# Rescheduling of the first activation chunks, their row statistics, and the turn of the per-layer input inside the weight-unit loops

A Trainium2 kernel in raw Bass, reviewed for correctness before it was run.

## The reference

~~~python
import jax, jax.numpy as jnp
from jax import lax
import numpy as np
D_MODEL = 2048
BATCH = 1
SEQ = 256
DEPTH = 1
D_FF = 5632
PLE_DIM = 256
HGRN_WIDTH = D_MODEL // 2
HGRN_HEAD_DIM = 128
HGRN_HEADS = HGRN_WIDTH // HGRN_HEAD_DIM
CHUNK = 64
LRU_WIDTH = D_MODEL - HGRN_WIDTH
LRU_BLOCKS = 8
LRU_BLOCK_DIM = LRU_WIDTH // LRU_BLOCKS
CONV_WIDTH = 4
LRU_C = 8.0
EPS = 1e-6
IN_COLS = 4 * HGRN_WIDTH + 2 * LRU_WIDTH
kernel_name = "hymba_hgrn2_rglru_macaron_block"
def rmsnorm(x, g):
    xf = x.astype(jnp.float32)
    y = xf * lax.rsqrt(jnp.mean(xf * xf, axis=-1, keepdims=True) + EPS)
    return (y * g.astype(jnp.float32)).astype(x.dtype)
def swiglu(h, w_gate, w_up, w_down):
    return (jax.nn.silu(h @ w_gate) * (h @ w_up)) @ w_down
def hgrn2_chunkwise(q, k, v, logf):
    Bn, S, H, dk = q.shape
    dv = v.shape[-1]
    n = S // CHUNK
    def to_chunks(t):
        return t.reshape(Bn, n, CHUNK, H, t.shape[-1]).transpose(1, 0, 3, 2, 4)
    causal = jnp.tril(jnp.ones((CHUNK, CHUNK), dtype=bool))
    def step(state, inp):
        qc, kc, vc, lf = inp
        b = jnp.cumsum(lf, axis=2)
        o_inter = jnp.einsum('bhtk,bhkv->bhtv', qc * jnp.exp(b), state)
        diff = b[:, :, :, None, :] - b[:, :, None, :, :]
        decay = jnp.exp(jnp.where(causal[:, :, None], diff, -jnp.inf))
        scores = jnp.einsum('bhtk,bhtsk,bhsk->bhts', qc, decay, kc)
        o = o_inter + jnp.einsum('bhts,bhsv->bhtv', scores, vc)
        b_last = b[:, :, -1:, :]
        new_state = jnp.exp(b_last[:, :, 0, :])[..., None] * state + jnp.einsum(
            'bhsk,bhsv->bhkv', kc * jnp.exp(b_last - b), vc)
        return new_state, o
    s0 = jnp.zeros((Bn, H, dk, dv), jnp.float32)
    _, o = lax.scan(step, s0, (to_chunks(q), to_chunks(k), to_chunks(v), to_chunks(logf)))
    return o.transpose(1, 0, 3, 2, 4).reshape(Bn, S, H, dv)
def hgrn2_group(q, f_pre, i, g, lb, g_norm):
    Bn, S, _ = q.shape
    shp = (Bn, S, HGRN_HEADS, HGRN_HEAD_DIM)
    f = lb + (1.0 - lb) * jax.nn.sigmoid(f_pre.astype(jnp.float32))
    logf = jnp.log(f)
    k = 1.0 - f
    o = hgrn2_chunkwise(q.astype(jnp.float32).reshape(shp), k.reshape(shp),
                        i.astype(jnp.float32).reshape(shp), logf.reshape(shp))
    o = rmsnorm(o, g_norm) * jax.nn.silu(g.astype(jnp.float32).reshape(shp))
    return o.reshape(Bn, S, HGRN_WIDTH).astype(q.dtype)
def rglru_group(xb, gate, conv_w, conv_b, w_a, b_a, w_x, b_x, lam):
    Bn, S, _ = xb.shape
    xf = xb.astype(jnp.float32)
    xc = lax.conv_general_dilated(
        xf, conv_w.astype(jnp.float32)[:, None, :], window_strides=(1,),
        padding=[(CONV_WIDTH - 1, 0)], dimension_numbers=('NWC', 'WIO', 'NWC'),
        feature_group_count=LRU_WIDTH) + conv_b.astype(jnp.float32)
    xr = xc.reshape(Bn, S, LRU_BLOCKS, LRU_BLOCK_DIM)
    blk = (LRU_BLOCKS, LRU_BLOCK_DIM)
    r = jax.nn.sigmoid(jnp.einsum('bsnc,ncd->bsnd', xr, w_a.astype(jnp.float32))
                       + b_a.astype(jnp.float32).reshape(blk))
    ig = jax.nn.sigmoid(jnp.einsum('bsnc,ncd->bsnd', xr, w_x.astype(jnp.float32))
                        + b_x.astype(jnp.float32).reshape(blk))
    log_a = -LRU_C * r * jax.nn.softplus(-lam.astype(jnp.float32).reshape(blk))
    a = jnp.exp(log_a)
    u = jnp.sqrt(-jnp.expm1(2.0 * log_a)) * (ig * xr)
    def combine(c1, c2):
        a1, b1 = c1
        a2, b2 = c2
        return a1 * a2, a2 * b1 + b2
    _, h = lax.associative_scan(combine, (a, u), axis=1)
    y = h.reshape(Bn, S, LRU_WIDTH) * jax.nn.gelu(gate.astype(jnp.float32))
    return y.astype(xb.dtype)
def setup_inputs(seed: int = 0) -> dict:
    key = jax.random.key(seed)
    ks = jax.random.split(key, 32)
    f32 = jnp.float32
    def nrm(k, shape, fan_in):
        return jax.random.normal(k, shape, f32) * (fan_in ** -0.5)
    def gain(k, shape):
        return 1.0 + 0.05 * jax.random.normal(k, shape, f32)
    def small(k, shape):
        return 0.01 * jax.random.normal(k, shape, f32)
    a8 = jax.random.uniform(ks[20], (DEPTH, LRU_WIDTH), f32, 0.9, 0.999)
    a_base = a8 ** (1.0 / LRU_C)
    lam = jnp.log(a_base) - jnp.log1p(-a_base)
    return {
        "x": jax.random.normal(ks[0], (BATCH, SEQ, D_MODEL), f32),
        "p": jax.random.normal(ks[1], (DEPTH, BATCH, SEQ, PLE_DIM), f32),
        "ffn1_norm": gain(ks[2], (DEPTH, D_MODEL)),
        "ffn1_w_gate": nrm(ks[3], (DEPTH, D_MODEL, D_FF), D_MODEL),
        "ffn1_w_up": nrm(ks[4], (DEPTH, D_MODEL, D_FF), D_MODEL),
        "ffn1_w_down": nrm(ks[5], (DEPTH, D_FF, D_MODEL), D_FF),
        "mix_norm": gain(ks[6], (DEPTH, D_MODEL)),
        "w_in": nrm(ks[7], (DEPTH, D_MODEL, IN_COLS), D_MODEL),
        "hgrn_lower_bounds": 0.5 * jax.random.normal(ks[8], (DEPTH + 1, HGRN_WIDTH), f32),
        "hgrn_g_norm": gain(ks[9], (DEPTH, HGRN_HEAD_DIM)),
        "conv_w": nrm(ks[10], (DEPTH, CONV_WIDTH, LRU_WIDTH), CONV_WIDTH),
        "conv_b": small(ks[11], (DEPTH, LRU_WIDTH)),
        "lru_w_a": nrm(ks[12], (DEPTH, LRU_BLOCKS, LRU_BLOCK_DIM, LRU_BLOCK_DIM), LRU_BLOCK_DIM),
        "lru_b_a": small(ks[13], (DEPTH, LRU_WIDTH)),
        "lru_w_x": nrm(ks[14], (DEPTH, LRU_BLOCKS, LRU_BLOCK_DIM, LRU_BLOCK_DIM), LRU_BLOCK_DIM),
        "lru_b_x": small(ks[15], (DEPTH, LRU_WIDTH)),
        "lru_lambda": lam,
        "w_out": nrm(ks[16], (DEPTH, D_MODEL, D_MODEL), D_MODEL),
        "ffn2_norm": gain(ks[17], (DEPTH, D_MODEL)),
        "ffn2_w_gate": nrm(ks[18], (DEPTH, D_MODEL, D_FF), D_MODEL),
        "ffn2_w_up": nrm(ks[19], (DEPTH, D_MODEL, D_FF), D_MODEL),
        "ffn2_w_down": nrm(ks[21], (DEPTH, D_FF, D_MODEL), D_FF),
        "ple_norm": gain(ks[22], (DEPTH, D_MODEL)),
        "ple_w_gate": nrm(ks[23], (DEPTH, D_MODEL, D_MODEL), D_MODEL),
        "ple_b_gate": small(ks[24], (DEPTH, D_MODEL)),
        "ple_w_proj": nrm(ks[25], (DEPTH, PLE_DIM, D_MODEL), PLE_DIM),
        "final_norm": gain(ks[26], (D_MODEL,)),
    }
def reference(x, p, ffn1_norm, ffn1_w_gate, ffn1_w_up, ffn1_w_down, mix_norm, w_in,
              hgrn_lower_bounds, hgrn_g_norm, conv_w, conv_b, lru_w_a, lru_b_a, lru_w_x,
              lru_b_x, lru_lambda, w_out, ffn2_norm, ffn2_w_gate, ffn2_w_up, ffn2_w_down,
              ple_norm, ple_w_gate, ple_b_gate, ple_w_proj, final_norm):
    lb_all = jnp.cumsum(jax.nn.softmax(hgrn_lower_bounds.astype(jnp.float32), axis=0), axis=0)
    H1, H2, H3, H4 = HGRN_WIDTH, 2 * HGRN_WIDTH, 3 * HGRN_WIDTH, 4 * HGRN_WIDTH
    for l in range(DEPTH):
        h = rmsnorm(x, ffn1_norm[l])
        x = x + 0.5 * swiglu(h, ffn1_w_gate[l], ffn1_w_up[l], ffn1_w_down[l])
        h = rmsnorm(x, mix_norm[l])
        z = h @ w_in[l]
        o_hgrn = hgrn2_group(z[..., :H1], z[..., H1:H2], z[..., H2:H3], z[..., H3:H4],
                             lb_all[l], hgrn_g_norm[l])
        o_lru = rglru_group(z[..., H4:H4 + LRU_WIDTH], z[..., H4 + LRU_WIDTH:],
                            conv_w[l], conv_b[l], lru_w_a[l], lru_b_a[l],
                            lru_w_x[l], lru_b_x[l], lru_lambda[l])
        x = x + jnp.concatenate([o_hgrn, o_lru], axis=-1) @ w_out[l]
        h = rmsnorm(x, ffn2_norm[l])
        x = x + 0.5 * swiglu(h, ffn2_w_gate[l], ffn2_w_up[l], ffn2_w_down[l])
        h = rmsnorm(x, ple_norm[l])
        gate = jax.nn.sigmoid(h @ ple_w_gate[l] + ple_b_gate[l])
        x = x + gate * (p[l] @ ple_w_proj[l])
    return rmsnorm(x, final_norm)
_drawn_inputs = setup_inputs
def setup_inputs(seed=0):
    import zlib
    import numpy as np
    out = dict(_drawn_inputs(seed))
    spreads = {}
    factors = {'hgrn_g_norm': 2.868,
     'conv_b': 3.772,
     'lru_b_a': 64.0,
     'lru_b_x': 64.0,
     'ffn2_norm': 3.384,
     'ple_norm': 160.173,
     'ple_b_gate': 200.0}
    for name, (base, spread) in spreads.items():
        noise = np.random.default_rng([zlib.crc32(name.encode()), seed]).standard_normal(out[name].shape)
        drawn = base * np.exp(spread * noise) if base else spread * noise
        out[name] = __import__('jax').numpy.asarray(drawn.astype(out[name].dtype))
    for name, factor in factors.items():
        out[name] = (out[name] * factor).astype(out[name].dtype)
    return out
~~~

## The kernel before

This version passed the check below.

Parts that the change does not touch are left out, as marked.

~~~python
from contextlib import ExitStack
import concourse.bass as bass
from concourse import mybir
ALU = mybir.AluOpType
ACT = mybir.ActivationFunctionType
AX = mybir.AxisListType
F32 = mybir.dt.float32
F32R = mybir.dt.float32r
BF16 = mybir.dt.bfloat16
I16 = mybir.dt.int16
I32 = mybir.dt.int32
P = 128
TILES = 2
TOK = TILES * P
N = 512
UK = 2
RING = 4
EPS = 1e-6
LEVELS = [1, 2, 4, 8, 16, 32, 64]
SERIES = [15, 13, 11, 9, 7, 5, 3]
class Uses:
    def __init__(self, read):
# ... lines 23 to 30 left out
def block_kernel(nc, A, out):
    D = A["x"].shape[-1]
    FF = A["ffn1_w_gate"].shape[-1]
    PLE = A["p"].shape[-1]
    HW = A["hgrn_lower_bounds"].shape[-1]
    LW = A["conv_w"].shape[-1]
    CONV = A["conv_w"].shape[-2]
    KT = D // P
    XC = D // N
    CT = N // P
    UD = KT // UK
    CH = FF // N
    HALF = [(CH + 1) // 2, CH // 2]
    CHUNK0 = [0, HALF[0]]
    HEADS = HW // P
    NB = LW // P
# ... lines 47 to 54 left out
    DOWN = [HALF[h] * CT // UK for h in range(2)]
    OUT = [6, 2]
    FFN_UNITS = 2 * UD * CH + XC * sum(DOWN)
    U_IN = FFN_UNITS
    U_OUT = [U_IN + UD * 12, U_IN + UD * 12 + XC * OUT[0]]
    U_FFN = [0, U_OUT[1] + XC * OUT[1]]
    U_PROJ = U_FFN[1] + FFN_UNITS
    U_GATE = U_PROJ + XC
    UNITS = U_GATE + XC * UD
    MIX = U_FFN[1] - U_IN
# ... lines 65 to 67 left out
    Z = [("gate", 0, 4 * HW + LW), ("xb", 0, 4 * HW), ("gate", 1, 4 * HW + LW + N), ("xb", 1, 4 * HW + N)]
    for g in range(2):
        Z += [("f", g, HW + g * N), ("q", g, g * N), ("v", g, 2 * HW + g * N), ("g", g, 3 * HW + g * N)]
    TURNED = [ci for ci, z in enumerate(Z) if z[0] in ("gate", "xb", "f", "q")]
    OUT_KT = [list(range(HEADS, KT)) + list(range(4)), list(range(4, HEADS))]
    LRU0 = [16, 32]
    SCORE = {0: 61, 1: 64, 2: 73, 3: 76, 4: 87, 5: 90, 6: 99, 7: 102}
    O_AT = {h: u + 3 for h, u in SCORE.items()}
    Y_AT = {0: 74, 1: 84, 2: 100, 3: 110}
    B_AT, A_AT = {0: 55, 1: 67, 2: 79, 3: 93}, {0: 59, 1: 71, 2: 85, 3: 97}
    GATED_AT = {0: 72, 1: 83, 2: 99, 3: 109}
    with ExitStack() as ctx:
        def sb(name, shape, dt=F32):
            return ctx.enter_context(nc.sbuf_tensor(name, shape, dt))
        def sem(name):
            return ctx.enter_context(nc.semaphore(name))
        x = sb("x_res", [P, TILES, D])
        xt_hi, xt_lo = sb("xt_hi", [P, KT, TOK], F32R), sb("xt_lo", [P, KT, TOK], F32R)
        HT = HALF[0] * CT
        h_hi, h_lo = sb("h_hi", [P, HT, TOK], F32R), sb("h_lo", [P, HT, TOK], F32R)
        raw = sb("raw", [P, RING, UK, N])
        w_hi, w_lo = sb("w_hi", [P, RING, UK, N], F32R), sb("w_lo", [P, RING, UK, N], F32R)
# ... lines 90 to 113 left out
        ple_b, fin_g = mix[:, TILES * D:TILES * D + D], mix[:, TILES * D + D:TILES * D + 2 * D]
        p_sb = fT[:, 0:UK, :]
        PK = 20
        prm = zt[:, :, 0:P]
        acc = [ctx.enter_context(nc.psum_tensor(f"acc{i}", [P, TILES, N], F32)) for i in range(2)]
        tb = [ctx.enter_context(nc.psum_tensor(f"tb{i}", [P, UK, TOK], F32)) for i in range(2)]
        mm = ctx.enter_context(nc.psum_tensor("mm", [P, 2, N], F32))
        gain_in, params_in, x_in = sem("gain_in"), sem("params_in"), [sem(f"x_in{n}") for n in range(XC)]
        lru_w_in, late_in, out_done = sem("lru_w_in"), sem("late_in"), sem("out_done")
        raw_in = [sem(f"raw_in{s}") for s in range(RING)]
        hi_ready, lo_ready, unit_done = sem("hi_ready"), sem("lo_ready"), sem("unit_done")
        accs = Uses({"act": sem("acc_read_by_act"), "dve": sem("acc_read_by_dve")})
        turns = Uses({"act": sem("turn_read_by_act"), "dve": sem("turn_read_by_dve")})
        mids = Uses({"act": sem("mid_read_by_act"), "dve": sem("mid_read_by_dve")})
        turned, mid_done, turn_hi = sem("turned"), sem("mid_done"), sem("turn_hi")
        zeroed, consts = sem("zeroed"), sem("consts")
        exps_in, exps_out, lam_ready = sem("exps_in"), sem("exps_out"), sem("lam_ready")
        squared, ms_ready, rs_ready = sem("squared"), sem("ms_ready"), sem("rs_ready")
        conv_ready, ratio_ready, root_ready = sem("conv_ready"), sem("ratio_ready"), sem("root_ready")
        tanh_ready, decay_ready = sem("tanh_ready"), sem("decay_ready")
        lru_y, lru_hi, lru_out = sem("lru_y"), sem("lru_hi"), sem("lru_out")
        levels_ready = sem("levels_ready")
        oms_ready, ors_ready, gated = sem("oms_ready"), sem("ors_ready"), sem("gated")
        sig_ready, x_final, scaled = sem("sig_ready"), sem("x_final"), sem("scaled")
        last_done, last_pre = sem("last_done"), sem("last_pre")
        final_dve, final_act = sem("final_dve"), sem("final_act")
        own_dve, own_pool = sem("own_dve"), sem("own_pool")
        block = ctx.enter_context(nc.Block())
        X_LAST = {1: ("down", 0, 1), 2: ("out", 1), 3: ("down", 1, 1)}
        squares_made, squared_at = [0], {}
        hi_at = {}
        def wait_x_chunk(eng, nu, n):
            if nu == 0:
                eng.wait_ge(x_in[n], 16)
            elif nu == 4:
                eng.wait_ge(x_final, n + 1)
            else:
                eng.wait_ge(*accs.done(accs.at[(*X_LAST[nu], n)]))
        @block.tensor
        def _(pe):
            def wait_use(uses, index):
                if index >= 2:
                    pe.wait_ge(*uses.done(index - 2))
            def tile_products(slot, stat, kts, i, pair, first, last):
                hi, lo = stat
                o, col = acc[pair][:, i, :], slice(i * P, (i + 1) * P)
                for k, kt in enumerate(kts):
                    pe.matmul(o, hi[:, kt, col], w_hi[:, slot, k, :], start=first and k == 0, stop=False)
                    pe.matmul(o, hi[:, kt, col], w_lo[:, slot, k, :], start=False, stop=False)
                    m = pe.matmul(o, lo[:, kt, col], w_hi[:, slot, k, :], start=False, stop=last and k == UK - 1)
                return m
            def unit(u, slot, stat, kts, pair, first, last):
                pe.wait_ge(lo_ready, u + 1)
                for i in range(TILES):
                    m = tile_products(slot, stat, kts, i, pair, first, last)
                m.then_inc(unit_done, 1)
            XT, HH = (xt_hi, xt_lo), (h_hi, h_lo)
            def turn(index, pieces, free=None):
                if free is None:
                    wait_use(turns, index)
# ... lines 174 to 178 left out
            def turn_x(nu, n):
                wait_x_chunk(pe, nu, n)
                for h in range(2):
                    index = turns.add(("x", nu, n, h), "dve")
                    turn(index, [(tb[index % 2][:, e, i * P:(i + 1) * P],
                                  x[:, i, (CT * n + 2 * h + e) * P:(CT * n + 2 * h + e + 1) * P])
                                 for e in range(2) for i in range(TILES)])
            def wait_x(nu, kt):
                pe.wait_ge(*turns.done(turns.at["x", nu, kt // CT, kt % CT // 2]))
            def ffn(f):
                for half in range(2):
# ... lines 190 to 213 left out
                    with pe.Fori(0, nch - 1) as it:
                        for w in range(2):
                            s, v = accs.done(first_acc + w - 2)
                            pe.wait_ge(s, it + v)
                            for j in range(UD):
                                u = up + 2 * UD + w * UD + j
                                unit(it * (2 * UD) + u, u % RING, XT, range(UK * j, UK * j + UK), w,
                                     j == 0, j == UD - 1)
                                if w == 0 and j == 1:
                                    s, v = accs.done(accs.at["ffn_up", f, c0])
                                    pe.wait_ge(s, it + v)
                                    for h in range(2):
                                        s, v = turns.done(first_turn + h - 2)
                                        turn(first_turn + h,
                                             [(tb[(first_turn + h) % 2][:, e, i * P:(i + 1) * P],
                                               zt[:, i, (2 * h + e) * P:(2 * h + e + 1) * P])
                                              for e in range(2) for i in range(TILES)], free=(s, it * 2 + v))
                    for n in range(XC):
                        index = accs.add(("down", f, half, n), "dve")
                        wait_use(accs, index)
                        for j in range(DOWN[half]):
                            if n == 0 and j == 0:
                                pe.wait_ge(*turns.done(turns.at["a", f, c0 + nch - 2, 1]))
                            if n == 0 and j == DOWN[half] - 2:
                                pe.wait_ge(*turns.done(turns.at["a", f, c0 + nch - 1, 1]))
                            u = down + n * DOWN[half] + j
                            unit(u, u % RING, HH, range(UK * j, UK * j + UK), index % 2, j == 0,
                                 j == DOWN[half] - 1)
                            if j != 1:
                                continue
                            if n == 0:
                                pe.wait_ge(*accs.done(accs.at["ffn_up", f, c0 + nch - 1]))
                                for h in range(2):
                                    t = turns.add(("a", f, c0 + nch - 1, h), "dve")
                                    turn(t, [(tb[t % 2][:, e, i * P:(i + 1) * P],
                                              zt[:, i, (2 * h + e) * P:(2 * h + e + 1) * P])
                                             for e in range(2) for i in range(TILES)])
                            elif half == 1:
                                turn_x(2 * f + 1, n - 1)
                                if f == 1 and n == 1:
                                    pe.wait_ge(late_in, 48)
                                    t = turns.add(("p",), "dve")
                                    turn(t, [(tb[t % 2][:, e, i * P:(i + 1) * P],
                                              p_sb[:, i, e * P:(e + 1) * P])
                                             for e in range(2) for i in range(TILES)])
            def lru_products(h, pair):
                index = mids.add(("lru", h, pair), "act")
                if h == 0 and pair == 0:
                    pe.wait_ge(lru_w_in, 32)
                pe.wait_ge(*mids.done(index - 1))
                pe.wait_ge(conv_ready, CT * h + 2 * pair + 2)
                for w, wt in enumerate((wa_sb, wx_sb)):
                    for e in range(2):
                        b = 2 * pair + e
                        m = pe.matmul(mm[:, w, e * TOK:(e + 1) * TOK],
                                      wt[:, (CT * h + b) * P:(CT * h + b + 1) * P],
                                      xc[:, b * TOK:(b + 1) * TOK], start=True, stop=True)
                m.then_inc(mid_done, 1)
            def scores(head):
                s, e = head // 2, head % 2
                pe.wait_ge(*mids.done(mids.add(("score", head), "dve") - 1))
                pe.wait_ge(levels_ready, s + 1)
                def part_of(level, i):
                    return level[:, (e * TILES + i) * P:(e * TILES + i + 1) * P]
                for i in range(TILES):
                    for n, L in enumerate(LEVELS):
                        upper = part_of(qlev[n], i).rearrange("p (n two l) -> p n two l", two=2, l=L)[:, :, 1, :]
                        to = mm[:, i, 64 * n:64 * n + 64].rearrange("p (n l) -> p n l", l=L)
# ... lines 282 to 284 left out
                wait_use(turns, index)
                bank = tb[index % 2][:, :, :].rearrange("p a b -> p (a b)")
                q = qT[:, head % CT, :]
                for i in range(TILES):
# ... lines 289 to 292 left out
            def outputs(head):
# ... lines 294 to 296 left out
                pe.wait_ge(*accs.done(accs.at["z", 6 + CT * (head // CT)]))
                bank, col = tb[index % 2], slice(head % CT * P, (head % CT + 1) * P)
                pe.matmul(bank[:, 0, 0:P], sc[:, 0, :], v_sb[:, 0, col], start=True, stop=True)
                pe.matmul(bank[:, 1, 0:P], sc[:, 2, :], v_sb[:, 0, col], start=True, stop=False)
                pe.matmul(bank[:, 1, 0:P], sc[:, 1, :], v_sb[:, 1, col], start=False,
                          stop=True).then_inc(turned, 1)
            def mixer_side(j):
# ... lines 304 to 309 left out
                for ci in TURNED:
                    if j == UD * (ci + 1) + 1:
                        pe.wait_ge(*accs.done(accs.at["z", ci]))
                        for h in range(2):
                            t = turns.add((*Z[ci][:2], h), "dve" if Z[ci][0] == "f" else "act")
                            turn(t, [(tb[t % 2][:, e, i * P:(i + 1) * P],
                                      zt[:, i, (2 * h + e) * P:(2 * h + e + 1) * P])
                                     for e in range(2) for i in range(TILES)])
# ... lines 318 to 323 left out
                for s in range(HEADS // 2):
                    if j == Y_AT[s]:
                        pe.wait_ge(gated, s + 1)
                        t = turns.add(("y", s), "dve")
                        turn(t, [(tb[t % 2][:, e, i * P:(i + 1) * P],
                                  o_sb[:, i, ((2 * s + e) % CT) * P:((2 * s + e) % CT + 1) * P])
                                 for e in range(2) for i in range(TILES)])
# ... lines 331 to 363 left out
            for n in range(XC):
                index = accs.add(("proj", n), "act")
                wait_use(accs, index)
                if n == 0:
                    pe.wait_ge(*turns.done(turns.at["p",]))
                unit(U_PROJ + n, n % RING, HH, (PK, PK + 1), index % 2, True, True)
                if n == 1:
                    turn_x(3, XC - 1)
# ... lines 372 to 447 left out
        def _(act):
            def round_hi(u, slot, landed):
                act.wait_ge(raw_in[slot], landed * 16 + 16)
                if not (isinstance(u, int) and u < RING):
                    act.wait_ge(unit_done, u - (RING - 1))
                act.activation(w_hi[:, slot, :, :], raw[:, slot, :, :], ACT.Copy).then_inc(hi_ready, 1)
            def bank_of(key):
                act.wait_ge(turned, turns.at[key] + 1)
                return tb[turns.at[key] % 2]
            def hi_of(key, dst, src, **scale):
                ins = act.activation(dst, src, ACT.Copy, **scale)
                return ins
            def count_hi(key, ins):
                hi_at[key] = len(hi_at) + 1
                if ins is not None:
                    ins.then_inc(turn_hi, 1)
            def x_hi(nu, n):
                for h in range(2):
                    bank = bank_of(("x", nu, n, h))
                    for e in range(2):
                        kt = CT * n + 2 * h + e
                        ins = act.activation(xt_hi[:, kt, :], bank[:, e, :], ACT.Copy,
                                             scale=pv[:, 0, KT * nu + kt:KT * nu + kt + 1])
                    count_hi(("x", nu, n, h), ins)
            def square(src, total):
                if squares_made[0]:
                    act.wait_ge(squared, squares_made[0])
                act.activation(junk[:, 0:src.shape[-1]], src, ACT.Square, accum_out=total).then_inc(squared, 1)
                squares_made[0] += 1
            def squares(nu, n):
                wait_x_chunk(act, nu, n)
                for i in range(TILES):
                    square(x[:, i, n * N:(n + 1) * N], ssq[:, nu, i, n:n + 1])
                squared_at[nu] = squares_made[0]
            def silu_gate(f):
                for i in range(TILES):
                    ins = act.activation(silu[:, i, :], acc[0][:, i, :], ACT.Silu, scale=rs[:, 2 * f, i:i + 1])
                ins.then_inc(accs.read["act"], 1)
            def ffn(f):
                for half in range(2):
                    c0, nch = CHUNK0[half], HALF[half]
                    up, down = ffn_unit(f, half)
                    for j in range(2 * UD):
                        round_hi(up + j, j % RING, (up + j) // RING)
                        if half == 0 and f == 1:
                            if j == 0:
                                squares(2, 2)
                                x_hi(2, 1)
                            if j == 2:
                                squares(2, 3)
                                x_hi(2, 2)
                            if j == 4:
                                x_hi(2, 3)
                        if half == 0 and f == 0:
                            if 1 <= j < XC:
                                x_hi(0, j)
                            if XC <= j < 2 * XC:
                                squares(0, j - XC)
                            if j == 9:
                                act.wait_ge(exps_in, 1)
                                act.activation(t8[:, 0:3, :], t8[:, 0:3, :], ACT.Exp).then_inc(exps_out, 1)
                        if j == 10:
                            if half == 0:
                                act.wait_ge(rs_ready, 2 * f + 1)
                            act.wait_ge(unit_done, up + UD)
                            silu_gate(f)
                    t0, up0 = turns.at["a", f, c0, 0], accs.at["ffn_up", f, c0]
                    for c in range(c0 + 1, c0 + nch):
                        for h in range(2):
                            count_hi(("a", f, c - 1, h), None)
                    with act.Fori(0, nch - 1) as it:
                        for j in range(2 * UD):
                            u = up + 2 * UD + j
                            round_hi(it * (2 * UD) + u, j % RING, it * (2 * UD // RING) + u // RING)
                            if j == 4:
                                for h in range(2):
                                    act.wait_ge(turned, it * 2 + (t0 + h + 1))
                                    act.activation(h_hi[:, bass.ds(it * CT + 2 * h, 2), :],
                                                   tb[(t0 + h) % 2][:, :, :], ACT.Copy).then_inc(turn_hi, 1)
                            if j == 10:
                                act.wait_ge(unit_done, it * (2 * UD) + (up + 3 * UD))
                                s, v = accs.done(up0)
                                act.wait_ge(s, it + v)
                                silu_gate(f)
                    for n in range(XC):
                        for j in range(DOWN[half]):
                            u = down + n * DOWN[half] + j
                            round_hi(u, u % RING, u // RING)
                            if j == 2 and half == 1 and n >= 1:
                                squares(2 * f + 1, n - 1)
                            if j == 4 and n == 0:
                                for h in range(2):
                                    key = ("a", f, c0 + nch - 1, h)
                                    kt = CT * (nch - 1) + 2 * h
                                    count_hi(key, act.activation(h_hi[:, kt:kt + 2, :], bank_of(key)[:, :, :],
                                                                 ACT.Copy))
                            if j == 4 and half == 1 and n >= 1:
                                x_hi(2 * f + 1, n - 1)
                                if f == 1 and n == 1:
                                    count_hi(("p",), act.activation(h_hi[:, PK:PK + 2, :], bank_of(("p",))[:, :, :],
                                                                    ACT.Copy))
            def leave(ci):
                kind, g, _ = Z[ci]
                act.wait_ge(unit_done, U_IN + UD * (ci + 1))
                if ci == 0:
                    act.wait_ge(rs_ready, 2)
                dst = {"v": v_sb, "g": silu}.get(kind, zt)
                fn = {"gate": ACT.Gelu_apprx_tanh, "f": ACT.Sigmoid, "g": ACT.Silu}.get(kind, ACT.Copy)
                pair = acc[accs.at["z", ci] % 2]
                for i in range(TILES):
                    ins = act.activation(dst[:, i, :], pair[:, i, :], fn, scale=rs[:, 1, i:i + 1])
                ins.then_inc(accs.read["act"], 1)
            def copy_turned(kind, g):
                for h in range(2):
                    bank = bank_of((kind, g, h))
                    if kind == "xb":
                        if g == 1 and h == 0:
                            act.wait_ge(conv_ready, CT)
                        dst = xbT[:, 2 * h:2 * h + 2, 3:3 + TOK]
                    elif kind == "gate":
                        dst = geluT[g].rearrange("p (b t) -> p b t", b=CT)[:, 2 * h:2 * h + 2, :]
                    else:
                        dst = qT[:, 2 * h:2 * h + 2, :]
                        act.wait_ge(mid_done, mids.at["lru", 1, 1] + 1)
                    act.activation(dst, bank[:, :, :], ACT.Copy).then_inc(turns.read["act"], 1)
            def lru_sigmoids(h, pair):
                act.wait_ge(mid_done, mids.at["lru", h, pair] + 1)
# ... lines 575 to 590 left out
            def copy_o(head):
                bank = bank_of(("o", head))
                for i in range(TILES):
                    square(bank[:, i, 0:P], osq[:, head, i:i + 1])
                squared_at["o", head] = squares_made[0]
                hh = head % CT
                act.activation(o_sb[:, :, hh * P:(hh + 1) * P], bank[:, :, 0:P], ACT.Copy)\
                   .then_inc(turns.read["act"], 1)
            def mixer_side(j):
                if j == 2:
                    squares(1, 3)
                if j == 4:
                    x_hi(1, 3)
                for ci, (kind, g, _) in enumerate(Z):
                    if j == UD * (ci + 1) + 2:
# ... lines 606 to 608 left out
                for h in range(2):
# ... lines 610 to 619 left out
                    if j == b + 22:
                        act.wait_ge(lru_y, h + 1)
                        dst = h_hi[:, HEADS + CT * h:HEADS + CT * h + CT, :].rearrange("p b t -> p (b t)")
                        act.activation(dst, rg, ACT.Copy).then_inc(lru_hi, 1)
                for head in range(HEADS):
                    if j == O_AT[head] + 3:
                        copy_o(head)
                for s in range(HEADS // 2):
                    if j == Y_AT[s] + 3:
                        count_hi(("y", s), act.activation(h_hi[:, 2 * s:2 * s + 2, :], bank_of(("y", s))[:, :, :],
                                                          ACT.Copy, scale=pv[:, 1, 80:81]))
                if j == U_OUT[1] - U_IN + 4:
                    squares(2, 0)
                if j == U_OUT[1] - U_IN + 6:
                    squares(2, 1)
                    x_hi(2, 0)
            act.dma_start(prm[0:KT, 0, :], A["ffn1_norm"].rearrange("a (r c) -> (a r) c", c=P)).then_inc(gain_in, 16)
            act.wait_ge(consts, 1)
            act.activation(warm[:, :], mhalf[:, 0:1], ACT.Copy)
            act.wait_ge(*mids.done(mids.at["gain",]))
            x_hi(0, 0)
            ffn(0)
            for j in range(MIX):
# ... lines 643 to 645 left out
            for j in range(XC + UD * XC):
                u = U_PROJ + j
                round_hi(u, u % RING, u // RING)
                if j == 2:
                    squares(3, 3)
                if j == 4:
                    x_hi(3, 3)
                if 3 <= j < 3 + XC:
                    n = j - 3
                    act.wait_ge(unit_done, U_PROJ + n + 1)
                    act.activation(proj[:, :, n * N:(n + 1) * N], acc[accs.at["proj", n] % 2][:, :, :],
                                   ACT.Copy).then_inc(accs.read["act"], 1)
                for n in range(XC - 1):
                    if j == XC + UD * n + 11:
                        act.wait_ge(*accs.done(accs.at["ple", n]))
                        act.activation(zt[:, :, :], zt[:, :, :], ACT.Sigmoid).then_inc(sig_ready, 1)
                    if j == XC + UD * n + 13:
                        squares(4, n)
            for i in range(TILES):
                act.wait_ge(last_pre, i + 1)
# ... lines 666 to 670 left out
                act.wait_ge(scaled, i + 1)
                act.activation(proj[:, i, D // 2:D], proj[:, i, D // 2:D], ACT.Copy, scale=rs[:, 4, i:i + 1])\
                   .then_inc(final_act, 1)
        @block.vector
        def _(dve):
# ... lines 676 to 684 left out
            def bank_hi(key):
                dve.wait_ge(turn_hi, hi_at[key])
                return tb[turns.at[key] % 2]
            def x_lo(nu, n):
                for h in range(2):
                    bank = bank_hi(("x", nu, n, h))
# ... lines 691 to 695 left out
                    ins.then_inc(turns.read["dve"], 1)
            def h_lo_of(key, kt):
                dve.tensor_tensor(h_lo[:, kt:kt + 2, :], bank_hi(key)[:, :, :], h_hi[:, kt:kt + 2, :].bitcast(F32),
                                  ALU.subtract).then_inc(turns.read["dve"], 1)
            def row_factors(nu):
# ... lines 701 to 738 left out
                link(dve.tensor_tensor(lbs[:, 0, :], t[0], t[3], ALU.mult))
                link(dve.tensor_scalar(lbs[:, 1, :], lbs[:, 0, :], -1.0, 1.0, ALU.mult, ALU.add))
            def softplus():
                link(dve.tensor_scalar(t[4], t[2], 2.0, None, ALU.add))
                link(dve.reciprocal(t[4], t[4]))
                link(dve.tensor_tensor(t[4], t[2], t[4], ALU.mult))
                link(dve.tensor_tensor(t[5], t[4], t[4], ALU.mult))
                link(dve.tensor_scalar(t[6], t[5], 1.0 / SERIES[0], None, ALU.mult))
                for c in SERIES[1:]:
                    link(dve.scalar_tensor_tensor(out=t[6], in0=t[6], scalar=1.0 / c, in1=t[5], op0=ALU.add,
                                                  op1=ALU.mult))
                link(dve.scalar_tensor_tensor(out=t[6], in0=t[6], scalar=1.0, in1=t[4], op0=ALU.add, op1=ALU.mult))
                link(dve.tensor_scalar(t[0], lm, -1.0, 0.0, ALU.mult, ALU.max))
                link(dve.scalar_tensor_tensor(out=t[1], in0=t[6], scalar=2.0, in1=t[0], op0=ALU.mult, op1=ALU.add))
                dve.tensor_scalar(lam[:, 0, :], t[1], -8.0, None, ALU.mult)
                dve.tensor_scalar(lam[:, 1, :], t[1], 8.0, None, ALU.mult).then_inc(lam_ready, 1)
            def ffn(f):
                for half in range(2):
                    c0, nch = CHUNK0[half], HALF[half]
                    up, down = ffn_unit(f, half)
                    for j in range(2 * UD):
                        split(up + j, j % RING)
                        if half == 0 and f == 0:
                            if 1 <= j < XC:
                                x_lo(0, j)
                            if j == 8:
                                row_factors(0)
                            if j == 9:
                                exponents()
                            if j == 11:
                                lower_bounds()
                            if j == 13:
                                softplus()
                        if half == 0 and f == 1:
                            if j == 0:
                                out_to_x(1, 2)
                                x_lo(2, 1)
                            if j == 2:
                                out_to_x(1, 3)
                                x_lo(2, 2)
                            if j == 4:
                                x_lo(2, 3)
                            if j == 5:
                                row_factors(2)
                        if half == 1 and j == 2:
                            down_to_x(f, 0, XC - 1)
                    if half == 0:
                        dve.wait_ge(rs_ready, 2 * f + 1)
                    first, gate0 = hi_at["a", f, c0, 0], accs.at["ffn_gate", f, c0]
                    t0 = turns.at["a", f, c0, 0]
                    with dve.Fori(0, nch - 1) as it:
                        for j in range(2 * UD):
# ... lines 791 to 796 left out
                            if j == 4:
                                for h in range(2):
                                    dve.wait_ge(turn_hi, it * 2 + (first + h))
                                    hi = h_hi[:, bass.ds(it * CT + 2 * h, 2), :].bitcast(F32)
                                    dve.tensor_tensor(h_lo[:, bass.ds(it * CT + 2 * h, 2), :],
                                                      tb[(t0 + h) % 2][:, :, :], hi,
                                                      ALU.subtract).then_inc(turns.read["dve"], 1)
                    c = c0 + nch - 1
                    for n in range(XC):
                        for j in range(DOWN[half]):
                            u = down + n * DOWN[half] + j
                            split(u, u % RING)
                            if j == 2 and n == 0:
                                dve.wait_ge(unit_done, down)
                                dve.wait_ge(*accs.done(accs.at["ffn_gate", f, c]))
                                hidden(f)
                            if j == 2 and n >= 1:
                                down_to_x(f, half, n - 1)
                            if j == 4 and n == 0:
                                for h in range(2):
                                    h_lo_of(("a", f, c, h), CT * (nch - 1) + 2 * h)
                            if j == 4 and half == 1 and n >= 1:
                                x_lo(2 * f + 1, n - 1)
                                if f == 1 and n == 1:
                                    h_lo_of(("p",), PK)
            def conv(h, b):
                if b == 0:
                    dve.wait_ge(*turns.done(turns.at["xb", h, 1]))
                    if h:
                        dve.wait_ge(lru_y, h)
                k = CT * h + b
                y = xc[:, b * TOK:(b + 1) * TOK]
                def tap(t):
                    return pv[:, 1, 16 + NB * t + k:17 + NB * t + k]
                link(dve.tensor_scalar(y, xbT[:, b, 3:3 + TOK], tap(CONV - 1), pv[:, 1, 48 + k:49 + k],
                                       ALU.mult, ALU.add))
                for t in range(CONV - 2, -1, -1):
                    ins = dve.scalar_tensor_tensor(out=y, in0=xbT[:, b, t:t + TOK], scalar=tap(t), in1=y,
                                                   op0=ALU.mult, op1=ALU.add)
                    if t:
                        link(ins)
                ins.then_inc(conv_ready, 1)
            def forget(g, h):
                dve.wait_ge(turned, turns.at["f", g, h] + 1)
                dve.wait_ge(mid_done, mids.at["lru", 1, 1] + 1)
                bank = tb[turns.at["f", g, h] % 2]
                for e in range(2):
                    head = CT * g + 2 * h + e
# ... lines 845 to 861 left out
            def key_levels(s, piece):
# ... lines 863 to 867 left out
                for n in range(2 * piece, min(2 * piece + 2, 7)):
                    L = LEVELS[n]
# ... lines 870 to 883 left out
            def keep_scores(head):
# ... lines 885 to 898 left out
                dve.wait_ge(turned, turns.at["diag", head] + 1)
                bank = tb[turns.at["diag", head] % 2][:, :, :].rearrange("p a b -> p (a b)")
                dve.tensor_copy(sc[:, 2, :], bank[:, 2 * P:3 * P])
                for i in range(TILES):
# ... lines 903 to 915 left out
            def mixer_side(j):
                if j == 2:
                    down_to_x(0, 1, XC - 1)
                if j == 4:
                    x_lo(1, XC - 1)
                if j == 5:
                    row_factors(1)
                for h in range(2):
# ... lines 924 to 948 left out
                    if k == 22:
                        dve.wait_ge(lru_hi, h + 1)
                        blocks = slice(HEADS + CT * h, HEADS + CT * h + CT)
                        dve.tensor_tensor(h_lo[:, blocks, :].rearrange("p b t -> p (b t)"), rg,
                                          h_hi[:, blocks, :].bitcast(F32).rearrange("p b t -> p (b t)"),
                                          ALU.subtract).then_inc(lru_out, 1)
                for ci, (kind, g, _) in enumerate(Z):
# ... lines 956 to 958 left out
                for s in range(HEADS // 2):
# ... lines 960 to 969 left out
                    if j == Y_AT[s] + 3:
                        dve.scalar_tensor_tensor(
                            out=h_lo[:, 2 * s:2 * s + 2, :], in0=bank_hi(("y", s))[:, :, :], scalar=pv[:, 1, 80:81],
                            in1=h_hi[:, 2 * s:2 * s + 2, :].bitcast(F32), op0=ALU.mult,
                            op1=ALU.subtract).then_inc(turns.read["dve"], 1)
                for head in range(HEADS):
# ... lines 976 to 981 left out
                if j == U_OUT[1] - U_IN + 6:
                    x_lo(2, 0)
            dve.memset(prm[:, 1, :], 0.0).then_inc(zeroed, 1)
            dve.memset(xbT[:, :, 0:3], 0.0)
# ... lines 986 to 988 left out
            dve.wait_ge(*mids.done(mids.at["gain",]))
            x_lo(0, 0)
            ffn(0)
            for j in range(MIX):
# ... lines 993 to 1011 left out
            for j in range(XC + UD * XC):
# ... lines 1013 to 1015 left out
                if j == 4:
                    x_lo(3, XC - 1)
                if j == 5:
                    row_factors(3)
# ... lines 1020 to 1050 left out
        def _(pool):
# ... lines 1052 to 1079 left out
            pool.wait_ge(turned, turns.at["diag", HEADS - 1] + 1)
            pool.dma_start(p_sb, p_dram).then_inc(late_in, 16)
            pool.dma_start(ple_b, A["ple_b_gate"].to_broadcast([P, D])).then_inc(late_in, 16)
            pool.dma_start(fin_g, A["final_norm"].rearrange("(a d) -> a d", a=1).to_broadcast([P, D]))\
                .then_inc(late_in, 16)
            power(2)
            power(3)
# ... lines 1087 to 1089 left out
_INS = ["x", "p", "ffn1_norm", "ffn1_w_gate", "ffn1_w_up", "ffn1_w_down", "mix_norm", "w_in",
# ... lines 1091 to 1093 left out
def kernel(**inputs):
# ... lines 1095 to 1100 left out
    for name in _INS:
        a = _np.ascontiguousarray(inputs[name])
        arrays[f"in_{name}_dram"] = a
        args[name] = nc.dram_tensor(f"in_{name}_dram", a.shape, _mybir.dt.from_np(a.dtype), kind="ExternalInput").ap()
    shape = inputs["x"].shape
    out = nc.dram_tensor("out_dram", shape, _mybir.dt.float32, kind="ExternalOutput").ap()
# ... lines 1107 to 1110 left out
~~~

## The change

The kernel streams weight units through a four-slot ring: ScalarE rounds each to a high part, VectorE makes the low part, and TensorE consumes both. Side work is placed between units so that it does not hold up the ring. The change spreads the splitting of the first input's chunks 1 to 3 over units 1, 3 and 4, and moves the sums of squares to units 5 to 8 and the row factors to unit 9. It also turns the per-layer input `p` after unit 5 of the second down column, with its split at unit 8, so that no engine waits right behind `turn_x`.

~~~diff
--- before.py
+++ after.py
@@ -140,8 +140,9 @@
         own_dve, own_pool = sem("own_dve"), sem("own_pool")
         block = ctx.enter_context(nc.Block())
         X_LAST = {1: ("down", 0, 1), 2: ("out", 1), 3: ("down", 1, 1)}
         squares_made, squared_at = [0], {}
+        X0_AFTER = {1: 1, 3: 2, 4: 3}
         hi_at = {}
         def wait_x_chunk(eng, nu, n):
             if nu == 0:
                 eng.wait_ge(x_in[n], 16)
@@ -238,8 +239,14 @@
                                 pe.wait_ge(*turns.done(turns.at["a", f, c0 + nch - 1, 1]))
                             u = down + n * DOWN[half] + j
                             unit(u, u % RING, HH, range(UK * j, UK * j + UK), index % 2, j == 0,
                                  j == DOWN[half] - 1)
+                            if j == 5 and f == 1 and half == 1 and n == 1:
+                                pe.wait_ge(late_in, 48)
+                                t = turns.add(("p",), "dve")
+                                turn(t, [(tb[t % 2][:, e, i * P:(i + 1) * P],
+                                          p_sb[:, i, e * P:(e + 1) * P])
+                                         for e in range(2) for i in range(TILES)])
                             if j != 1:
                                 continue
                             if n == 0:
                                 pe.wait_ge(*accs.done(accs.at["ffn_up", f, c0 + nch - 1]))
@@ -249,14 +256,8 @@
                                               zt[:, i, (2 * h + e) * P:(2 * h + e + 1) * P])
                                              for e in range(2) for i in range(TILES)])
                             elif half == 1:
                                 turn_x(2 * f + 1, n - 1)
-                                if f == 1 and n == 1:
-                                    pe.wait_ge(late_in, 48)
-                                    t = turns.add(("p",), "dve")
-                                    turn(t, [(tb[t % 2][:, e, i * P:(i + 1) * P],
-                                              p_sb[:, i, e * P:(e + 1) * P])
-                                             for e in range(2) for i in range(TILES)])
             def lru_products(h, pair):
                 index = mids.add(("lru", h, pair), "act")
                 if h == 0 and pair == 0:
                     pe.wait_ge(lru_w_in, 32)
@@ -498,12 +499,12 @@
                                 x_hi(2, 2)
                             if j == 4:
                                 x_hi(2, 3)
                         if half == 0 and f == 0:
-                            if 1 <= j < XC:
-                                x_hi(0, j)
-                            if XC <= j < 2 * XC:
-                                squares(0, j - XC)
+                            if j in X0_AFTER:
+                                x_hi(0, X0_AFTER[j])
+                            if XC < j <= 2 * XC:
+                                squares(0, j - XC - 1)
                             if j == 9:
                                 act.wait_ge(exps_in, 1)
                                 act.activation(t8[:, 0:3, :], t8[:, 0:3, :], ACT.Exp).then_inc(exps_out, 1)
                         if j == 10:
@@ -542,11 +543,11 @@
                                     count_hi(key, act.activation(h_hi[:, kt:kt + 2, :], bank_of(key)[:, :, :],
                                                                  ACT.Copy))
                             if j == 4 and half == 1 and n >= 1:
                                 x_hi(2 * f + 1, n - 1)
-                                if f == 1 and n == 1:
-                                    count_hi(("p",), act.activation(h_hi[:, PK:PK + 2, :], bank_of(("p",))[:, :, :],
-                                                                    ACT.Copy))
+                            if j == 8 and half == 1 and f == 1 and n == 1:
+                                count_hi(("p",), act.activation(h_hi[:, PK:PK + 2, :], bank_of(("p",))[:, :, :],
+                                                                ACT.Copy))
             def leave(ci):
                 kind, g, _ = Z[ci]
                 act.wait_ge(unit_done, U_IN + UD * (ci + 1))
                 if ci == 0:
@@ -758,13 +759,12 @@
                     up, down = ffn_unit(f, half)
                     for j in range(2 * UD):
                         split(up + j, j % RING)
                         if half == 0 and f == 0:
-                            if 1 <= j < XC:
-                                x_lo(0, j)
-                            if j == 8:
+                            if j in X0_AFTER:
+                                x_lo(0, X0_AFTER[j])
+                            if j == 9:
                                 row_factors(0)
-                            if j == 9:
                                 exponents()
                             if j == 11:
                                 lower_bounds()
                             if j == 13:
@@ -816,10 +816,10 @@
                                 for h in range(2):
                                     h_lo_of(("a", f, c, h), CT * (nch - 1) + 2 * h)
                             if j == 4 and half == 1 and n >= 1:
                                 x_lo(2 * f + 1, n - 1)
-                                if f == 1 and n == 1:
-                                    h_lo_of(("p",), PK)
+                            if j == 8 and half == 1 and f == 1 and n == 1:
+                                h_lo_of(("p",), PK)
             def conv(h, b):
                 if b == 0:
                     dve.wait_ge(*turns.done(turns.at["xb", h, 1]))
                     if h:
~~~

## The check

The check is the build for the chip, then a run in the instruction-level simulator with its race detector on. The run must end, and the outputs must be finite and agree with the reference within bounds. The ways it can end:

A. it passes
B. a data race: two accesses to the same memory (SBUF, PSUM or DRAM) that nothing orders, a PSUM bank conflict among them
C. a semaphore race: a wait that different increments can meet, or an increment or clear that is not ordered with a wait and can change what the wait sees
D. deadlock or hang: instructions wait on each other for ever, whether the build finds the cycle, the simulator stops, or the run times out
E. NaN or inf turns up in an output or on the way
F. wrong values: finite, but they differ from the reference by more than the check allows
G. a read of memory that was never written or still holds another tile's data, or an access out of bounds
H. the build refuses the kernel: no space, an operand or instruction that the hardware rules do not allow, or a check of the builder such as low-precision accumulation
I. the chip stops the program with an error

## The review, before the run

The greatest risk is a wait cycle, since all ordering is by hand.

**First chunks, f=0 half=0.** TensorE's own turn positions are among the lines left out, but the diff does not touch them.
- The old schedule bounds them. ScalarE took chunk 2 between rounds 2 and 3 and chunk 3 between rounds 3 and 4. So TensorE turns chunk 2 before unit 3 and chunk 3 before unit 4.
- New `x_hi(0, 2)` follows `round_hi(3)`, which waits only on `raw_in`, because `u < RING`. Turning chunk 2 needs `x_lo(0, 1)`, still after split 1.
- Turning chunk 3 needs `x_lo(0, 2)`, now after split 3. That needs no finished unit, so even turns placed before unit 0 are met.
- New `x_hi(0, 3)` follows `round_hi(4)`, which waits for `unit_done` 1. This is the new dependency: it would lock only if TensorE asked for chunk 3 before unit 0.
- `wait_x(nu, kt)` selects one half chunk. In f=1 the same `ffn` code already has `x_hi(2, 3)` after a round that needs unit 0 done, so the wait there cannot be up front. Unit 4 needs chunk 2 (after split 3), and unit 6 needs chunk 3 (after split 4).
- ScalarE and VectorE use the same `X0_AFTER` map, and chunk order is unchanged. The `hi_at` values remain 1 to 8 for chunks 0 to 3.

**Squares and row factors.**
- `XC < j <= 2 * XC` gives j = 5 to 8 and chunks 0 to 3, with none lost. `squared_at[0]` remains 8.
- VectorE reaches `row_factors(0)` after split 9, which needs round 9. ScalarE issues `squares(0, 3)` before that round.
- ScalarE then waits at j=9 for `exps_in`. VectorE needs only split 9 and the eight squares before `exponents()`.
- `rs_ready` is first needed by ScalarE at j=10, after the Exp. Round 9 needs six finished units and no row factor, so no cycle closes.
- `x` is first overwritten in the down phase, well after these reads.

**The `p` turn.**
- `DOWN` is [12, 10], so j=5 and j=8 both exist in half 1. The new block stands before `if j != 1: continue`, so it is reached exactly once.
- `turns.add` order is still x(3,0,0), x(3,0,1), p, then x(3,1,·) at n=2. Index, bank parity and `turned` value are unchanged.
- TensorE's `wait_use` for `p` needs x(3,0,0) released. VectorE does that after split 4, already needed on the way to unit 5.
- ScalarE at j=8 has rounded units 5 to 8. VectorE can split units 5 to 7 meanwhile, so unit 5 and the turn can finish.
- VectorE releases `p` at j=8 of n=1. The first turn that needs it is x(3,1,1), after unit 1 of n=2.
- `count_hi` for `p` still follows x(3,0,·), with no other count between, so `turn_hi` targets hold.

**Buffers.**
- `h_hi` and `h_lo` slots 20 and 21 are outside half 1's twenty slots. Half 0's readers precede the `unit_done` values ScalarE has waited for; VectorE follows through `turn_hi`.
- `p_sb` is guarded by `pe.wait_ge(late_in, 48)`, all three loads.
- The Trainium skill's PSUM page says overlapping engine accesses to one bank and quadrant collide. Here VectorE follows ScalarE through `turn_hi`, and TensorE rewrites a `tb` bank only after VectorE's release.
- The open accumulation stays in `acc`, apart from `tb`, as before.
- The `proj` unit still waits for `turns.at["p",]`.

**Numerics.** No operand, shape or dtype changes; only instruction positions move.

The place that deserves the least trust is TensorE's hidden wait for chunk 3 in the first eight units. The f=1 schedule and `wait_x` both point to a wait per unit.

Chances: A 93%, B 2%, C 0.5%, D 3%, E 0.3%, F 0.5%, G 0.4%, H 0.2%, I 0.1%.

Forecast: A.

## The result

The version passed the check.

## Which parts matter

Each of these was run through the same check:

- the change without its part at lines 253 to 258 (from `if f == 1 and n == 1:`) of the kernel before: deadlocked ("DeadlockException: Deadlock detected! / simulate(): machine quiescent with 16 timeline(s) still parked — deadlock: /   core 0 I-10449: parked on SemWait { wait: SyncWait { sync_type: semaphore, id: 115, ant_name: Some("unit_done"), wait_mode: sem_ge_imm, wait_value: Some(668), wait_reg: None }, receive_overhead_ns: 8 }")

## Why

The check passed, so each wait was met and the race detector found no unordered pair in that run. The moves that could have locked the engines hold for these reasons.

**The `p` turn.** In the second down column TensorE issues unit 5, then turns `p`. ScalarE takes it after `round_hi` of j=8 and VectorE after `split` of j=8.
- Unit 5 needs round 5 and split 5. Both come before the j=8 waits in their own streams, so neither engine is parked ahead of what TensorE needs.
- Of the column's units, round 8 needs 0 to 4 finished: `act.wait_ge(unit_done, u - (RING - 1))`.
- A slip would be to leave the readers at j=4. ScalarE would then wait for `turned` before round 5, and TensorE would wait for unit 5 before it turned `p`. That is a cycle (not run).

**One turn, one release.** Each `turns.add(("p",), "dve")` takes one index, and VectorE gives one release in `h_lo_of(("p",), PK)`. The run with the old block left in deadlocked.
- With both blocks, `p` is turned twice, after unit 1 and after unit 5, but released once.
- If `done` counts one release for each earlier index, the target for each later piece is one higher than VectorE's count when it has released that piece. The next piece's release covers the gap until no piece follows.
- The last turned piece is the second half of chunk 3 of `nu` 3. Gate unit j=7 of column 0 needs it.
- With KT=16, UD=8 and CH=11, FFN_UNITS is 264, `U_PROJ` is 656 and `U_GATE` is 660. That unit is 667, and `unit_done` 668 means that it has finished.
- In VectorE's code, `x_lo(3, XC - 1)` at j=4 of the final loop is the last release printed. In TensorE's code, unit 667 comes after all the printed turns. TensorE would thus wait for a release that no later printed line gives, and the reported waiter would wait for TensorE.

The message fits this, but it shows only one of 16 parked timelines and names no engine. The `Uses` class and the gate's waits are among the lines left out.

**First chunks.** `X0_AFTER = {1: 1, 3: 2, 4: 3}` drives both ScalarE and VectorE, so their orders agree.
- Chunk 2 first feeds unit 4, and its split stands after that of unit 3. Chunk 3 first feeds unit 6, and its split stands after that of unit 4.
- Of the units, round 4 needs only unit 0 finished.
- Had chunk 3 been placed at j=10, round 10 would wait for unit 6 while unit 6 waited for chunk 3 (not run).
- TensorE's own turn positions are left out. The pass shows that they fit.

**Squares and row factors.** `XC < j <= 2 * XC` with `j - XC - 1` gives chunks 0 to 3 at j=5 to 8. `row_factors(0)` stands at j=9, and ScalarE first waits for `rs_ready` at j=10. Had the factors stood after split 11, VectorE would wait for round 11 while ScalarE sat at j=10 (not run).

**Buffers.** The `p` pieces go to slots 20 and 21, which half 1's twenty slots do not use. `pe.wait_ge(late_in, 48)` still stands before the turn.

The evidence does not settle whether any move saves time. It also does not show whether the moves in the first FFN depend on one another, as none was run alone.

## On a chip

A simulator pass does not show real engine timing, nor what unordered accesses would return on silicon. The Trainium skill's PSUM page says that the chip does not arbitrate two engines on one bank and quadrant but raises an error and may corrupt data, so for the moved pieces the `tb` banks rest on the `turned`, `turn_hi` and release counts. No chip run is shown.

## The review in hindsight

The forecast was right. The deciding step was to check for each moved reader which unit TensorE must finish first, and whether that reader's engine had already supplied it: "ScalarE at j=8 has rounded units 5 to 8. VectorE can split units 5 to 7 meanwhile, so unit 5 and the turn can finish."

It also checked that the new block "is reached exactly once" and that "Index, bank parity and `turned` value are unchanged." The deadlocked run confirms that this count matters: with a second turn of `p` the kernel stopped, and the reported wait is for unit 667. The review did not work out what an extra turn would do, but the version under review has none.

It named TensorE's hidden wait for chunk 3 as the least trusted place. That could not be closed from the lines printed, and the neighbouring `nu` 2 schedule was a fair ground for the guess. No real flaw shows.

## What to carry to other kernels

When a counted hand-off is moved inside a schedule, check that the old site is gone and that producers and releases still match one for one. In the run with the old turn left in, the wait that the message shows was for unit 667, after the whole second FFN in which the turn stands. Follow a count to its last waiter, because later releases can hide a shortfall of one until none is left.
